# A change to a kernel

A Trainium2 kernel in raw Bass. Each change is traced through the code before it is run; then its result is given, and at the end why.

## The inputs

From the reference program:

~~~python
D_MODEL = 1024
BATCH = 1
SEQ = 256
DEPTH = 1
DEC_BATCH = 8
DEC_SEQ = 4
PAST_LEN = 2048
PAGE_SIZE = 128
D_MIX = D_MODEL
GLA_WIDTH = D_MIX // 2
GLA_HEADS = 4
GLA_DV = GLA_WIDTH // GLA_HEADS
GLA_KDIM = GLA_WIDTH // 2
GLA_DK = GLA_KDIM // GLA_HEADS
GLA_LOWRANK = 16
GLA_NORMALIZER = 16.0
HGRN_WIDTH = D_MIX - GLA_WIDTH
HGRN_EXPAND = 128
HGRN_HEADS = HGRN_WIDTH // HGRN_EXPAND
HGRN_DK = HGRN_EXPAND
HGRN_FDIM = HGRN_HEADS * HGRN_DK
HGRN_DV = HGRN_WIDTH // HGRN_HEADS
D_IN = 2 * GLA_KDIM + 2 * GLA_WIDTH + GLA_LOWRANK + 2 * HGRN_FDIM + 2 * HGRN_WIDTH
CHUNK = 64
N_EXPERTS = 32
TOP_K = 4
D_FF = D_MODEL
SWIGLU_LIMIT = 7.0
SWIGLU_ALPHA = 1.702
MOE_BLOCK = 128
PLE_DIM = 256
EPS = 1e-6
kernel_name = 'hymba_gla_hgrn2_moe_ple_step'
_drawn_inputs = setup_inputs
def setup_inputs(seed: int = 0) -> dict:
    key = jax.random.key(seed)
    ks = jax.random.split(key, 25)
    f32 = jnp.float32
    def nrm(k, shape, scale):
        return jax.random.normal(k, shape, f32) * scale
    return {
        'x_prompt': nrm(ks[0], (BATCH, SEQ, D_MODEL), 1.0),
        'x_sample': nrm(ks[1], (DEC_BATCH, DEC_SEQ, D_MODEL), 1.0),
        'p_prompt': nrm(ks[2], (DEPTH, BATCH, SEQ, PLE_DIM), 1.0),
        'p_sample': nrm(ks[3], (DEPTH, DEC_BATCH, DEC_SEQ, PLE_DIM), 1.0),
        'state_gla': nrm(ks[4], (DEPTH, DEC_BATCH, GLA_HEADS, GLA_DK, GLA_DV), 0.5),
        'state_hgrn': nrm(ks[5], (DEPTH, DEC_BATCH, HGRN_HEADS, HGRN_DK, HGRN_DV), 0.5),
        'g_mix': 1.0 + nrm(ks[6], (DEPTH, D_MODEL), 0.1),
        'w_in': nrm(ks[7], (DEPTH, D_MODEL, D_IN), D_MODEL ** -0.5),
        'w_gk2': nrm(ks[8], (DEPTH, GLA_LOWRANK, GLA_KDIM), GLA_LOWRANK ** -0.5),
        'b_gk2': nrm(ks[9], (DEPTH, GLA_KDIM), 0.1),
        'gn_gla': 1.0 + nrm(ks[10], (DEPTH, GLA_DV), 0.1),
        'lb_logits': nrm(ks[11], (DEPTH + 1, HGRN_FDIM), 0.1),
        'gn_hgrn': 1.0 + nrm(ks[12], (DEPTH, HGRN_DV), 0.1),
        'w_out': nrm(ks[13], (DEPTH, D_MIX, D_MODEL), D_MIX ** -0.5),
        'g_ffn': 1.0 + nrm(ks[14], (DEPTH, D_MODEL), 0.1),
        'w_router': nrm(ks[15], (DEPTH, D_MODEL, N_EXPERTS), D_MODEL ** -0.5),
        'b_router': nrm(ks[16], (DEPTH, N_EXPERTS), 0.01),
        'w_gu': nrm(ks[17], (DEPTH, N_EXPERTS, D_MODEL, 2 * D_FF), D_MODEL ** -0.5),
        'b_gu': nrm(ks[18], (DEPTH, N_EXPERTS, 2 * D_FF), 0.02),
        'w_dn': nrm(ks[19], (DEPTH, N_EXPERTS, D_FF, D_MODEL), D_FF ** -0.5),
        'b_dn': nrm(ks[20], (DEPTH, N_EXPERTS, D_MODEL), 0.02),
        'g_ple': 1.0 + nrm(ks[21], (DEPTH, D_MODEL), 0.1),
        'w_ple_gate': nrm(ks[22], (DEPTH, D_MODEL, D_MODEL), D_MODEL ** -0.5),
        'w_ple_proj': nrm(ks[23], (DEPTH, PLE_DIM, D_MODEL), PLE_DIM ** -0.5),
        'g_final': 1.0 + nrm(ks[24], (D_MODEL,), 0.1),
    }
def setup_inputs(seed=0):
    import zlib
    import numpy as np
    out = dict(_drawn_inputs(seed))
    spreads = {}
    factors = {'b_gu': 6.013, 'b_dn': 6.925, 'g_ple': 3.56}
    for name, (base, spread) in spreads.items():
        noise = np.random.default_rng([zlib.crc32(name.encode()), seed]).standard_normal(out[name].shape)
        drawn = base * np.exp(spread * noise) if base else spread * noise
        out[name] = __import__('jax').numpy.asarray(drawn.astype(out[name].dtype))
    for name, factor in factors.items():
        out[name] = (out[name] * factor).astype(out[name].dtype)
    return out
~~~

## The kernel

This version passes the check below. Parts that the changes do not touch are left out, as marked.

~~~python
from contextlib import ExitStack
import concourse.bass as bass
from concourse import mybir
F32 = mybir.dt.float32
I32 = mybir.dt.int32
U32 = mybir.dt.uint32
ALU = mybir.AluOpType
ACT = mybir.ActivationFunctionType
AX_X = mybir.AxisListType.X
P = 128
BANK = 512
EPS = 1e-6
SLOTS = 64
SWIGLU_LIMIT = 7.0
SWIGLU_ALPHA = 1.702
GLA_NORMALIZER = 16.0
CHUNK = 64
class Links:
    def __init__(self, eng, sem, base=0):
        self.eng, self.sem, self.base, self.n = eng, sem, base, 0
    def add(self, ins):
        self.n += 1
        ins.then_inc(self.sem, 1)
    def wait(self):
        self.eng.wait_ge(self.sem, self.base + self.n)
def build(nc, io, out):
    D = io["x_prompt"].shape[2]
    L = io["x_prompt"].shape[1]
    SB, SL = io["x_sample"].shape[:2]
    S = SB * SL
    T = L + S
    E = io["w_router"].shape[2]
    FF = io["w_dn"].shape[2]
    PLE = io["w_ple_proj"].shape[1]
    GH, GK, GV = io["state_gla"].shape[2:]
    HH, HK, HV = io["state_hgrn"].shape[2:]
    RANK = io["w_gk2"].shape[1]
    KD = D // P
    KF = FF // P
    TT = L // P
    NT = TT + 1
    NCH = L // CHUNK
    PAIRS = GH * GK // P
    HEADS = GH + HH
    KU = PAIRS + HH
    TOPK = 4
    BLOCKS = -(-T // SLOTS)
# ... lines 48 to 50 left out
    G = 4
# ... lines 52 to 60 left out
    NG = len(group_cols)
    Z_Q1, Z_K1, Z_Q2, Z_F2, Z_V, Z_I2, Z_G1, Z_G2 = 0, 2, 4, 8, 12, 16, 20, 24
    NZ = NG * G
    WSLOTS = 4
    UNITS = KD + KF // 2
    UCOLS = 2 * FF
    assert 2 * FF == 2 * D
    with ExitStack() as ctx:
        def sb(name, shape, dt=F32):
            return ctx.enter_context(nc.sbuf_tensor(name, shape, dt))
        def sem(name):
            return ctx.enter_context(nc.semaphore(name))
        ring = sb("ring", [P, UNITS * UCOLS])
        at = [0]
        def carve(*dims):
            n = 1
            for d in dims:
                n *= d
            v = ring[:, at[0]:at[0] + n]
            at[0] += n
            if len(dims) == 1:
                return v
            names = "abcd"[:len(dims)]
            return v.rearrange("p (" + " ".join(names) + ") -> p " + " ".join(names),
                               **{k: d for k, d in zip(names, dims)})
# ... lines 86 to 112 left out
        wst = sb("wst", [P, WSLOTS, KD, P])
# ... lines 114 to 123 left out
        QUAD = 4
# ... lines 125 to 154 left out
        NV = 4 * KD + PAIRS + 2 * HH + 2
        vec_rows = sb("vec_rows", [NV, P])
        vecT = sb("vecT", [P, NV])
        V_MIX, V_FFN, V_PLE, V_FIN, V_BGK = 0, KD, 2 * KD, 3 * KD, 4 * KD
        V_LB = V_BGK + PAIRS
        V_GN = V_LB + 2 * HH
# ... lines 161 to 190 left out
        ps = ctx.enter_context(nc.psum_tensor("ps", [P, 8, BANK], F32))
# ... lines 192 to 219 left out
        w_loaded = [sem(f"w_loaded{i}") for i in range(WSLOTS)]
        z_done = sem("z_done")
        z_copied = sem("z_copied")
# ... lines 223 to 241 left out
        o_done = sem("o_done")
        o_copied = sem("o_copied")
        osq_ready = sem("osq_ready")
        oss_ready = sem("oss_ready")
        orinv_ready = sem("orinv_ready")
        o_ready = sem("o_ready")
# ... lines 248 to 250 left out
        smp_ready = sem("smp_ready")
# ... lines 252 to 257 left out
        s0_stored = sem("s0_stored")
        sp_stored = sem("sp_stored")
        h_done = sem("h_done")
# ... lines 261 to 280 left out
        u_loaded = [sem(f"u_loaded{i}") for i in range(UNITS + 2)]
        u_used = sem("u_used")
# ... lines 283 to 315 left out
        ov_y_copied = sem("ov_y_copied")
        ov_st_done = sem("ov_st_done")
        ov_st_copied = sem("ov_st_copied")
        ov_cb_done = sem("ov_cb_done")
        ov_added = sem("ov_added")
        pg_done = sem("pg_done")
        pg_sig = sem("pg_sig")
        out_copied = [sem(f"out_copied{t}") for t in range(NT)]
        out_stored = sem("out_stored")
        block = ctx.enter_context(nc.Block())
        LOOP_G = 5
        LATE = LOOP_G * G
        SQ_LAST = 1 + KD + KD // 2
        SUM_BANK = (7, 0, 7)
        P_BANK = (0, 1, 5, 0, 1, 0, 1, 0)
        O_BANK = (2, 3, 2, 3, 0, 1, 2, 3)
        O_SUMS = (4, 0)
        CB_BANK = (6, 7, 4, 5)
        LAST_BANK = (0, 6, 2, 4)
        XG_BANK = (2, 3, 6, 7)
        PAIRS_E = E // 2
        CB_ALL = (PAIRS_E - 1) * (KD // 2)
        U_ALL = E * UNITS
        def unit_src(e, c):
            if c < KD:
                return io["w_gu"][0, e, c * P:(c + 1) * P, :]
            c = 2 * (c - KD)
            return io["w_dn"][0, e, c * P:(c + 2) * P, :].rearrange("(c p) n -> p c n", p=P)
        slots = [ring[:, c * UCOLS:(c + 1) * UCOLS] for c in range(UNITS)]
        slots.append(vmask[:].rearrange("p i b v -> p (i b v)"))
        slots.append(acc[:].rearrange("p c t -> p (c t)")[:, 0:UCOLS])
        V_SLOT, A_SLOT = UNITS, UNITS + 1
        PP0 = E - KD
        slot_of, before, turn = [], [], []
        queue = [(i, None) for i in range(UNITS + 2)]
        for u in range(U_ALL):
            i, prev = queue.pop(0)
            if i == A_SLOT and u >= (PP0 - 2) * UNITS:
                i, prev = queue.pop(0)
            turn.append(slot_of.count(i) + 1)
            slot_of.append(i)
            before.append(prev)
            queue.append((i, u))
        last_use = {i: u for u, i in enumerate(slot_of)}
        assert last_use[A_SLOT] < PP0 * UNITS
        pg_slots = sorted((i for i in range(UNITS)), key=lambda i: last_use[i])[0:KD // 2]
        def weights(e, c):
            return slots[slot_of[e * UNITS + c]]
        def wait_weights(eng, e, c):
            u = e * UNITS + c
            eng.wait_ge(u_loaded[slot_of[u]], 16 * turn[u])
        def as_unit(v, c):
            return v if c < KD else v.rearrange("p (c n) -> p c n", c=2)
        def unit_dst(c):
            return as_unit(slots[c], c)
        def most_rows(eng):
            eng.wait_ge(cnt_ready, 1)
            return eng.value_load(cnt_i[0:1, E:E + 1], min_val=0, max_val=T)
        def overflow_blocks(eng, most, body, after=None):
            n = eng.alloc_register(f"blocks_{eng.engine.name}")
            eng.reg_mov(n, 0)
            with eng.If(most > SLOTS):
                with eng.Fori(0, E) as e:
                    c = eng.value_load(cnt_i[0:1, bass.ds(e, 1)], min_val=0, max_val=T)
                    with eng.Fori(1, BLOCKS) as j:
                        with eng.If(c > j * SLOTS):
                            body(eng.snap(n, min_val=0, max_val=E * BLOCKS), e, j)
                            eng.reg_add(n, n, 1)
                if after:
                    after(eng.snap(n, min_val=1, max_val=E * BLOCKS))
        @block.sync
        def _(sp):
            cols = [(io["w_in"], c0 + j * P) for c0 in group_cols for j in range(G)]
            cols += [(io["w_out"], j * P) for j in range(KD)]
            def load_cols(i):
                w, c0 = cols[i]
                if i >= WSLOTS:
                    last = i - WSLOTS
                    if last < NZ:
                        sp.wait_ge(z_done, last + 1)
                    else:
                        sp.wait_ge(h_done, last - NZ + 1)
                sp.dma_start(wst[:, i % WSLOTS], w[0, :, c0:c0 + P].rearrange("(c p) n -> p c n", p=P)) \
                    .then_inc(w_loaded[i % WSLOTS], 16)
            def state_dram(gla, hgrn, u):
                if u < PAIRS:
                    return gla[0][:, 2 * u:2 * u + 2].rearrange("b h k v -> (h k) b v")
                return hgrn[0][:, u - PAIRS].rearrange("b k v -> k b v")
            def load_state(u):
                sp.dma_start(states[u], state_dram(io["state_gla"], io["state_hgrn"], u)).then_inc(state_loaded[u], 16)
            for i in range(LATE + G):
                load_cols(i)
                if i == G:
                    sp.wait_ge(bgu_loaded, 16)
                    sp.dma_start(b_dn, io["b_dn"][0]).then_inc(bdn_loaded, 16)
                if i == NZ // 2:
                    for u in range(2):
                        load_state(u)
            sp.wait_ge(att_done, HEADS)
            for u in range(2, KU):
                load_state(u)
# ... lines 417 to 419 left out
            sp.dma_start(out[2][0, 0].rearrange("(u h) k v -> (h k) u v", h=2), s_hist[:, 0:PAIRS, NCH - 1, :]) \
                .then_inc(sp_stored, 16)
            sp.dma_start(out[3][0, 0].rearrange("h k v -> k h v"), s_hist[:, PAIRS:KU, NCH - 1, :]).then_inc(sp_stored, 16)
            def store_state(u):
                sp.wait_ge(su_used, u + 1 if u < PAIRS else HH + u + 1)
                sp.dma_start(state_dram(out[4], out[5], u), states[u]).then_inc(s0_stored, 16)
            for i in range(2):
                load_cols(NZ + i)
            for u in range(PAIRS):
                store_state(u)
            for i in range(2, G):
                load_cols(NZ + i)
            for u in range(PAIRS, KU):
                store_state(u)
            sp.wait_ge(su_done, 3)
            sp.wait_ge(o_ready, HEADS)
            sp.wait_ge(sp_stored, 16 * 2)
            sp.wait_ge(s0_stored, 16 * KU)
            for c in range(UNITS):
                if c < KD - WSLOTS:
                    load_cols(NZ + WSLOTS + c)
                sp.dma_start(unit_dst(c), unit_src(0, c)).then_inc(u_loaded[slot_of[c]], 16)
            for u in range(UNITS, U_ALL):
                e, c = u // UNITS, u % UNITS
                if u == A_SLOT:
                    sp.wait_ge(h_done, KD)
                if before[u] is not None:
                    sp.wait_ge(u_used, before[u] + 1)
                sp.dma_start(as_unit(weights(e, c), c), unit_src(e, c)).then_inc(u_loaded[slot_of[u]], 16)
            most = most_rows(sp)
            def load_block(n, e, j):
                sp.wait_ge(u_used, U_ALL)
                sp.wait_ge(ov_sel, n * 2 + 1)
                for c in range(UNITS):
                    sp.dma_start(unit_dst(c), unit_src(e, c)).then_inc(u_loaded[c], 16)
            def reload_last(n):
                sp.wait_ge(ov_added, n * KD)
                sp.dma_start(unit_dst(UNITS - 1), unit_src(E - 1, UNITS - 1)).then_inc(u_loaded[UNITS - 1], 16)
            overflow_blocks(sp, most, load_block, reload_last)
            for c in range(KD // 2):
                sp.wait_ge(u_used, last_use[pg_slots[c]] + 1)
                sp.dma_start(slots[pg_slots[c]].rearrange("p (c n) -> p c n", c=2),
                             io["w_ple_gate"][0, 2 * c * P:(2 * c + 2) * P, :].rearrange("(c p) n -> p c n", p=P)) \
                    .then_inc(w_loaded[c], 16)
            for half in range(2):
                sp.wait_ge(out_copied[1], half + 1)
# ... lines 466 to 471 left out
        def _(pool):
            lk = Links(pool, pool_link)
            lk.add(pool.memset(ident[:], 0.0))
            lk.add(pool.memset(ones[:], 1.0))
            lk.add(pool.memset(reset[:], 1.0))
            lk.add(pool.memset(maskf, 1.0))
            lk.add(pool.memset(seqmask[:], 1.0))
            lk.add(pool.memset(eps[:], EPS))
            lk.add(pool.memset(bgu[:], 0.0))
            lk.add(pool.iota(iota_i, pattern=[[1, BLOCKS * SLOTS]], base=1, channel_multiplier=0))
            lk.wait()
            pool.affine_select(out=ident[:], in_=ident[:], compare_op=ALU.not_equal, fill=1.0, base=0,
                               pattern=[[-1, P]], channel_multiplier=1).then_inc(consts_ready, 1)
            pool.dma_start(bgu[0:E, :], io["b_gu"][0]).then_inc(bgu_loaded, 16)
            pool.affine_select(out=upper[:], in_=ones[:], compare_op=ALU.is_gt, fill=0.0, base=0,
                               pattern=[[1, P]], channel_multiplier=-1).then_inc(consts_ready, 1)
            pool.memset(reset[:, 0:L].rearrange("p (n c) -> p n c", c=CHUNK)[:, :, 0:1], 0.0).then_inc(consts_ready, 1)
            pool.memset(reset[:, L:T].rearrange("p (n c) -> p n c", c=SL)[:, :, 0:1], 0.0).then_inc(consts_ready, 1)
            lk.add(pool.affine_select(out=maskf, in_=maskf, compare_op=ALU.is_ge, fill=0.0, base=0,
                                      pattern=[[1, P + 32]], channel_multiplier=-1))
            lk.wait()
            lk.add(pool.memset(maskf[0:CHUNK, CHUNK:P], 0.0))
            lk.add(pool.affine_select(out=maskf[0:32, P:P + 32], in_=ones[0:32, 0:32], compare_op=ALU.is_ge, fill=0.0,
                                      base=0, pattern=[[1, 32]], channel_multiplier=-1))
            lk.wait()
            lk.add(pool.affine_select(out=maskf[0:32, P:P + 32], in_=maskf[0:32, P:P + 32], compare_op=ALU.is_ge,
                                      fill=0.0, base=0, pattern=[[-SL, 32 // SL], [0, SL]], channel_multiplier=1))
            lk.add(pool.affine_select(out=seqmask[:], in_=seqmask[:], compare_op=ALU.is_ge, fill=0.0, base=0,
                                      pattern=[[-SL, SB]], channel_multiplier=1))
            lk.wait()
            pool.affine_select(out=seqmask[:], in_=seqmask[:], compare_op=ALU.is_ge, fill=0.0, base=SL - 1,
                               pattern=[[SL, SB]], channel_multiplier=-1).then_inc(consts_ready, 1)
            pool.wait_ge(consts_ready, 5)
            for j in range(4):
                pool.dma_start(smask[j * S:(j + 1) * S, :], seqmask[:]).then_inc(smask_loaded, 16)
            pool.tensor_copy(maski[:], maskf).then_inc(consts_ready, 1)
            pool.wait_ge(consts_ready, 6)
            for j in range(1, 4):
                pool.dma_start(maski[j * S:(j + 1) * S, P:P + S], maski[0:S, P:P + S]).then_inc(smask_loaded, 16)
            pool.tensor_copy(iota1[:], iota_i).then_inc(consts_ready, 1)
            pool.memset(qr_pad, 0.0).then_inc(consts_ready, 1)
            pool.memset(qb_pad, 0.0).then_inc(consts_ready, 1)
            pool.memset(idx8[:], 0).then_inc(consts_ready, 1)
            pool.memset(top8[:], 0.0).then_inc(consts_ready, 1)
            pool.memset(rankp[:], 0.0).then_inc(rows_zeroed, 1)
            pool.wait_ge(rows_zeroed, 1)
            pool.wait_ge(qk_ready, 1)
            pool.memset(att, 0.0).then_inc(att_zeroed, 1)
            pool.memset(kend_tok, 0.0).then_inc(att_zeroed, 1)
            pool.wait_ge(smask_loaded, 16 * 7)
            pool.wait_ge(v_copied, NT)
            for i in range(2):
                pool.tensor_tensor(vmask[:, i], v_smp[:, i].unsqueeze(1).to_broadcast([P, SB, P]),
                                   smask[:].unsqueeze(2).to_broadcast([P, SB, P]), ALU.mult).then_inc(vm_ready, 1)
            pool.wait_ge(ss_ready, 2)
            pool.memset(tok[32:64, TT, :], 0.0).then_inc(tok_zeroed, 1)
            pool.wait_ge(tok_zeroed, 1)
            pool.memset(tok[64:P, TT, :], 0.0).then_inc(tok_zeroed, 1)
        @block.scalar
        def _(act):
# ... lines 532 to 551 left out
            def inv_rms(k):
                act.preload_act_table_set("natural_log_exp_and_others")
                act.wait_ge(ss_ready, k + 1)
                to, src = (slice(0, E), slice(E, 2 * E)) if k == 1 else (slice(0, P), slice(0, P))
                lk.add(act.activation(lnbuf[to], ps[src, SUM_BANK[k], 0:T], ACT.Ln, bias=eps[src, 0:1], scale=1.0 / D))
                lk.wait()
                act.activation(rinv[to], lnbuf[to], ACT.Exp, scale=-0.5).then_inc(rinv_ready, 1)
# ... lines 559 to 571 left out
            def copy_groups(g0, g1):
                with act.Fori(g0, g1) as g:
                    for j in range(G):
                        act.wait_ge(z_done, g * G + (j + 1))
                        act.copy(z[:, bass.ds(g * G + j, 1), :], ps[:, j:j + 1, 0:T]).then_inc(z_copied, 1)
            act.wait_ge(z_copied, G)
            copy_groups(1, 3)
            act.wait_ge(z_copied, 3 * G)
            act.activation(e_q[:, 2:6, :], z[:, Z_Q2:Z_Q2 + G, :], ACT.Sigmoid).then_inc(sig_ready, 1)
            act.activation(e_k[:, 2:6, :], z[:, Z_F2:Z_F2 + G, :], ACT.Sigmoid).then_inc(sig_ready, 1)
# ... lines 582 to 588 left out
            copy_groups(3, 4)
            act.wait_ge(d3_ready, 1)
            act.activation(e_end, lam, ACT.Exp).then_inc(e_ready, 1)
            copy_groups(4, 5)
            act.wait_ge(z_copied, LATE)
            act.activation(acc[:, 0:G, :], z[:, Z_I2:Z_I2 + G, :], ACT.Sigmoid).then_inc(sig_ready, 1)
            def copy_late(i, bank):
                act.wait_ge(z_done, LATE + i + 1)
                act.copy(z[:, LATE + i, :], ps[:, bank, 0:T]).then_inc(z_copied, 1)
            for i in range(G):
                copy_late(i, (6, 7, 0, 1)[i])
            act.wait_ge(z_copied, LATE + G)
            act.wait_ge(v_ready, 1)
            act.activation(acc[:, 0:G, :], z[:, Z_G1:Z_G1 + G, :], ACT.Sigmoid).then_inc(sig_ready, 1)
            def heads_rinv(i):
                act.wait_ge(oss_ready, 4 * (i + 1))
                a = osq[:, 4 * i:4 * (i + 1), :]
                lk.add(act.activation(a, ps[:, O_SUMS[i]:O_SUMS[i] + 4, 0:T], ACT.Ln, bias=eps[:, 0:1], scale=1.0 / P))
                lk.wait()
                act.activation(a, a, ACT.Exp, scale=-0.5).then_inc(orinv_ready, 1)
            def copy_heads(*heads):
                for h in heads:
                    act.wait_ge(o_done, h + 1)
                    act.copy(o_raw[:, h, :], ps[:, O_BANK[h], 0:T]).then_inc(o_copied, 1)
                    act.activation(osq[:, h, :], ps[:, O_BANK[h], 0:T], ACT.Square).then_inc(osq_ready, 1)
            for i in (4, 5):
                copy_late(i, i - 4)
            copy_heads(0, 1)
            for i in (6, 7):
                copy_late(i, i - 6)
            act.wait_ge(z_copied, NZ)
            act.activation(z[:, Z_G2:Z_G2 + G, :], z[:, Z_G2:Z_G2 + G, :], ACT.Sigmoid).then_inc(sig_ready, 1)
            copy_heads(2, 3, 4, 5)
            heads_rinv(0)
            copy_heads(6, 7)
            heads_rinv(HEADS // 4 - 1)
            for c in range(KD):
                act.wait_ge(h_ready, c + 1)
                act.activation(squares[:, c, :], hT[:, c, :], ACT.Square).then_inc(sq_ready, 1)
            inv_rms(1)
            act.wait_ge(rc_done, 1)
            act.copy(rcol[:, 0:TT], ps[:, 1, 0:TT * P:P]).then_inc(rc_copied, 1)
            act.copy(rcol[0:S, TT:NT], ps[0:S, 1, TT * P:TT * P + 1]).then_inc(rc_copied, 1)
            act.wait_ge(rc_copied, 2)
            for t, (t0, n) in enumerate(tiles):
                act.wait_ge(xn_done, t + 1)
                act.activation(tok[0:n, t, :], ps[0:n, 2 + 2 * t:4 + 2 * t, :].rearrange("p b n -> p (b n)"), ACT.Copy,
                               scale=rcol[0:n, t:t + 1]).then_inc(xn_copied, 1)
            act.wait_ge(pk_ready, 1)
            act.activation(pk[:], pk[:], ACT.Exp).then_inc(pk_exp, 1)
            act.wait_ge(gateT_done, 1)
            act.copy(gateT, ps[0:E, 0, 0:T]).then_inc(gateT_copied, 1)
            def copy_gathered(g, j):
                act.wait_ge(xg_done, QUAD * g + j + 1)
                bank = XG_BANK[j] if g == 0 else 2
                act.copy(xsT[g % 2][:, 2 * j:2 * j + 2].rearrange("p c x s -> p (c x s)"), ps[:, bank, :]).then_inc(xs_copied, 1)
            def copy_rows(e):
                act.wait_ge(u_used, (e + 1) * UNITS)
                to = y2[e // 2 % 2][(e % 2) * SLOTS:(e % 2 + 1) * SLOTS]
                for half in range(2 if e < E - 1 else 1):
                    act.copy(to[:, half * BANK:(half + 1) * BANK], ps[half * SLOTS:(half + 1) * SLOTS, 5, :]).then_inc(yr_copied, 1)
# ... lines 650 to 714 left out
        def _(pe):
            def mm(o, lhsT, rhs, start, stop):
                return pe.matmul(o, lhsT, rhs, start=start, stop=stop, skip_group_check=True)
            def unit(h):
                return h // 2 if h < GH else h - GH + PAIRS
# ... lines 720 to 728 left out
            def project_chunk(j, a):
                for c in range(KD):
                    if a is acc and j == 0:
                        pe.wait_ge(xg0_ready, c + 1)
                    ins = mm(ps[:, j, 0:T], wst[:, j, c, :], a[:, c, :], c == 0, c == KD - 1)
                ins.then_inc(z_done, 1)
            pe.wait_ge(xT_copied_a, KD // 2)
            pe.wait_ge(xT_copied_v, KD // 2)
            for j in range(G):
                pe.wait_ge(w_loaded[j], 16)
                project_chunk(j, acc)
                if j == 0:
# ... lines 741 to 755 left out
            with pe.Fori(1, LOOP_G) as g:
                for j in range(G):
                    pe.wait_ge(w_loaded[j], 16 * (g + 1))
                    pe.wait_ge(z_copied, g * G + (j + 1 - G))
                    project_chunk(j, aT)
            pe.wait_ge(small_loaded, 16 * 2)
# ... lines 762 to 766 left out
            ins.then_inc(pT_done, 1)
            def project_late(i, bank):
                pe.wait_ge(w_loaded[i % G], 16 * (LOOP_G + i // G + 1))
                for c in range(KD):
                    ins = mm(ps[:, bank, 0:T], wst[:, i % G, c, :], aT[:, c, :], c == 0, c == KD - 1)
                ins.then_inc(z_done, 1)
            pe.wait_ge(qk_ready, 1)
            pe.wait_ge(z_copied, LATE)
            for t in range(TT):
                for u in range(KU):
# ... lines 777 to 797 left out
            for h in range(HEADS):
# ... lines 799 to 806 left out
                mm(ps[r, b, L:T], e_k[:, u, L:T], q[:, L:T], True, True).then_inc(att_done, 1)
            pe.wait_ge(z_copied, LATE + 2)
            k = 0
            for u in range(KU):
                if u == 3:
                    pe.wait_ge(att_masked, HEADS)
                    project_late(2, 0)
                if u == 5:
# ... lines 815 to 825 left out
            def q_decayed(h):
                return qb_pad[:, unit(h), h % 2, :] if h < GH else e_b[:, unit(h), :]
            pe.wait_ge(z_copied, LATE + G)
            for i in range(2):
                for h in range(4 * i, 4 * i + 4):
# ... lines 831 to 836 left out
                ins.then_inc(si_done, 1)
            def head_out(h):
                u, qb, b = unit(h), q_decayed(h), O_BANK[h]
                r = slice((h % 4) * S, (h % 4 + 1) * S)
                for t in range(TT):
                    mm(ps[:, b, t * P:(t + 1) * P], tok[:, t, h * P:(h + 1) * P], att[:, h, t * P:(t + 1) * P], t == 0, False)
                mm(ps[:, b, L:T], v_smp[r, h // 4, :], att[r, h, L:T], False, False)
                for n in range(1, NCH):
                    mm(ps[:, b, n * CHUNK:(n + 1) * CHUNK], s_hist[:, u, n - 1, :], qb[:, n * CHUNK:(n + 1) * CHUNK], False, False)
                mm(ps[:, b, L:T], smp[:, h // 4, :], ident[:, (h % 4) * S:(h % 4 + 1) * S], False, True).then_inc(o_done, 1)
            def state_products(half):
                for j in range(HH):
                    r = slice(j * S, (j + 1) * S)
                    ins = mm(ps[:, 4 + j, :], kend_smp[r, 1, :],
                             vmask[r, 1, half * 4:half * 4 + 4, :].rearrange("p b v -> p (b v)"), True, True)
                ins.then_inc(su_done, 1)
            def head_sums(i):
                for h in range(4 * i, 4 * i + 4):
                    pe.wait_ge(osq_ready, h + 1)
                    pe.wait_ge(o_copied, h + 1)
                    mm(ps[:, O_SUMS[i] + h % 4, 0:T], ones[:], osq[:, h, :], True, True).then_inc(oss_ready, 1)
            pe.wait_ge(s_ready, 1)
            pe.wait_ge(vm_ready, 2)
            for half in range(2):
                for h in range(GH):
                    r, k = slice(h * S, (h + 1) * S), slice((h % 2) * GK, (h % 2 + 1) * GK)
                    ins = mm(ps[k, 4 + 2 * (h // 2) + half, :], kend_smp[r, 0, k],
                             vmask[r, 0, half * 4:half * 4 + 4, :].rearrange("p b v -> p (b v)"), True, True)
            ins.then_inc(su_done, 1)
            pe.wait_ge(smp_ready, 1)
            project_late(4, 0)
            project_late(5, 1)
            pe.wait_ge(smp_ready, 2)
            head_out(0)
            head_out(1)
            pe.wait_ge(su_used, PAIRS)
            state_products(0)
            for i in (6, 7):
                pe.wait_ge(z_copied, LATE + i - 1)
                project_late(i, i - 6)
            for h in (2, 3):
                pe.wait_ge(o_copied, h - 1)
                pe.wait_ge(osq_ready, h - 1)
                head_out(h)
            pe.wait_ge(su_used, PAIRS + HH)
            state_products(1)
            for h in (4, 5):
                pe.wait_ge(z_copied, LATE + h + 3)
                head_out(h)
            pe.wait_ge(su_used, PAIRS + 2 * HH)
            head_sums(0)
            for h in (6, 7):
                head_out(h)
            head_sums(1)
            def stream_chunk(c):
                pe.wait_ge(sq_ready, 1 + c + 1)
                pe.wait_ge(xg_ready, c + 1)
                ins = mm(ps[E:2 * E, SUM_BANK[1], 0:T], ones[:, 0:E], squares[:, c, :], c == 0, c == KD - 1)
                if c == KD - 1:
                    ins.then_inc(ss_ready, 1)
                ins = mm(ps[0:E, 1, 0:T], w_rt[:, c, :], aT[:, c, :], c == 0, c == KD - 1)
                if c == KD - 1:
                    ins.then_inc(lg_done, 1)
            def project_out(c, h0, h1):
                for h in range(h0, h1):
                    ins = mm(ps[:, 4 + c % 4, 0:T], wst[:, (NZ + c) % WSLOTS, h, :], acc[:, h, :], h == 0, h == HEADS - 1)
                return ins
            pe.wait_ge(o_ready, HEADS // 2)
            pe.wait_ge(orinv_ready, 1)
            for c in range(4):
                pe.wait_ge(w_loaded[(NZ + c) % WSLOTS], 16 * (NG + 1))
                project_out(c, 0, HEADS // 2)
            pe.wait_ge(o_ready, HEADS)
            pe.wait_ge(orinv_ready, 2)
            for c in range(4):
                project_out(c, HEADS // 2, HEADS).then_inc(h_done, 1)
            for c in range(4, KD):
                pe.wait_ge(w_loaded[(NZ + c) % WSLOTS], 16 * (NG + 2))
                pe.wait_ge(h_ready, c - 3)
                project_out(c, 0, HEADS).then_inc(h_done, 1)
                stream_chunk(c - 4)
            for c in range(KD - 4, KD):
# ... lines 919 to 928 left out
            def rinv_columns(bank):
                for t, (t0, n) in enumerate(tiles):
                    ins = pe.transpose(ps[0:n, bank, t * P:t * P + E], rinv[0:E, t0:t0 + n], ident[0:E, 0:E])
                ins.then_inc(rc_done, 1)
# ... lines 933 to 952 left out
            def halves(bank, lhsT, rhs0, rhs1, start, stop):
                mm(ps[0:SLOTS, bank, :], lhsT, rhs0, start, stop)
                return mm(ps[SLOTS:P, bank, :], lhsT, rhs1, start, stop)
# ... lines 956 to 969 left out
            def combine(p, c, bank):
                ins = mm(ps[:, bank, 0:T], y2[p % 2][:, c * P:(c + 1) * P], selT[:], True, p > 0)
                if p == 0:
                    ins = mm(ps[:, bank, 0:T], b_dn[:, c * P:(c + 1) * P], gateT, False, True)
                return ins
            def combine_half(p, half):
                pe.wait_ge(yr_copied, 4 * p + 4)
                pe.wait_ge(st_copied, p + 1)
                if 4 * p + 2 * half:
                    pe.wait_ge(rows_added, 4 * p + 2 * half)
                if half:
                    pe.wait_ge(yr_copied, 4 * p + 6)
                for i in (2, 3, 0, 1):
                    ins = combine(p, 4 * half + i, CB_BANK[i])
                    if i % 2:
                        ins.then_inc(cb_done, 1)
            def bias(e):
                pe.wait_ge(ehot_ready, e + 1)
                for b in range(2):
                    halves(b, ehot[:], bgu[:, b * FF:b * FF + BANK], bgu[:, b * FF + BANK:(b + 1) * FF], True, False)
            def gate_up(e, c):
                wait_weights(pe, e, c)
                if e % QUAD == 0 and c % 2 == 0:
                    pe.wait_ge(xs_copied, e + c // 2 + 1)
                for b in range(2):
                    w, w0 = weights(e, c), b * FF
                    ins = halves(b, xsT[e // QUAD % 2][:, c, e % QUAD, :], w[:, w0:w0 + BANK], w[:, w0 + BANK:w0 + FF],
                                 False, c == KD - 1)
                ins.then_inc(u_used, 1)
            for c in range(4):
                gather_chunk(0, c)
            for e in range(E):
# ... lines 1002 to 1025 left out
                for c in range(KF // 2):
                    wait_weights(pe, e, KD + c)
                    for k in range(2):
# ... lines 1029 to 1031 left out
                        ins = halves(5, hidT[:, x0:x0 + SLOTS], w[:, w0:w0 + BANK], w[:, w0 + BANK:w0 + D],
                                     kc == 0, kc == KF - 1)
                    ins.then_inc(u_used, 1)
                    if c == 1 and e % 2 == 1:
                        pe.wait_ge(selg_ready, g + 1)
# ... lines 1037 to 1040 left out
                    if c == 2 and e >= PP0:
                        i = e - PP0
                        if i == 0:
                            pe.wait_ge(u_used, last_use[A_SLOT] + 1)
                        for k in range(PLE // P):
                            ins = mm(ps[:, 4, 0:T], w_pp[:, k, i * P:(i + 1) * P], pT[:, k, :], k == 0, k == PLE // P - 1)
# ... lines 1047 to 1050 left out
            def extra_block(n, e, j):
# ... lines 1052 to 1066 left out
                for c in range(KD):
                    x0 = (c % (KD // 2)) * P + (c // (KD // 2)) * SLOTS
                    pe.wait_ge(u_loaded[c], n * 16 + 16 * (turn[last_use[c]] + 1))
                    for b in range(2):
                        w0 = c * UCOLS + b * FF
# ... lines 1072 to 1082 left out
                for c in range(KF // 2):
                    pe.wait_ge(u_loaded[KD + c], n * 16 + 16 * (turn[last_use[KD + c]] + 1))
                    for k in range(2):
                        kc = 2 * c + k
# ... lines 1087 to 1110 left out
            def final_chunk(c):
                pe.wait_ge(fin_ready, c + 1)
                for t, (t0, n) in enumerate(tiles):
                    if t < TT or c < KD // 2:
                        b = (6, 2, 4)[t] + c // 4
                        pe.transpose(ps[0:n, b, (c % 4) * P:(c % 4 + 1) * P], fin[:, c, t0:t0 + n], ident[:])
            def final_sums(c, start, stop):
                for t, (t0, n) in enumerate(tiles):
                    ins = mm(ps[0:n, 5, t:t + 1], squares[:, c, t0:t0 + n], ones[:, 0:1], start and t == 0, stop)
                return ins
            for c in range(KD):
                if c >= 2:
                    pe.wait_ge(pg_scaled, (0, 0, 0, 1, 2, 4, 5, 6)[c])
                for k in range(KD):
                    if c == 0:
                        if k % 2 == 0:
                            pe.wait_ge(w_loaded[k // 2], 16 * (NG + 3))
                        pe.wait_ge(xg_ready, KD + k + 1)
                    ins = mm(ps[:, P_BANK[c], 0:T], slots[pg_slots[k // 2]][:, (k % 2) * D + c * P:(k % 2) * D + (c + 1) * P], aT[:, k, :], k == 0, k == KD - 1)
# ... lines 1130 to 1148 left out
        def _(dve):
# ... lines 1150 to 1156 left out
            for c in range(KD):
                if c % 2 == 0:
                    dve.wait_ge(xT_copied_a, c // 2 + 1)
                else:
                    dve.wait_ge(xT_copied_v, c // 2 + 1)
                dve.tensor_scalar(acc[:, c, :], hT[:, c, :], vecT[:, V_MIX + c:V_MIX + c + 1], None, ALU.mult).then_inc(xg0_ready, 1)
            l0, l1 = vecT[:, V_LB:V_LB + HH], vecT[:, V_LB + HH:V_LB + 2 * HH]
            lk.add(dve.tensor_tensor(lbt[:, 0], l0, l1, ALU.max))
# ... lines 1165 to 1171 left out
            for j in range(G):
                dve.wait_ge(z_done, j + 1)
                dve.tensor_tensor(z[:, j, :], ps[:, j, 0:T], rinv[:], ALU.mult).then_inc(z_copied, 1)
            dve.wait_ge(gs_done, 1)
            for u in range(PAIRS):
# ... lines 1177 to 1192 left out
            dve.wait_ge(sig_ready, 2)
            dve.wait_ge(z_copied, 3 * G)
            q2, f2 = z[:, Z_Q2:Z_Q2 + HH, :], z[:, Z_F2:Z_F2 + HH, :]
            lk.add(dve.tensor_tensor(q2, q2, e_q[:, PAIRS:KU, :], ALU.mult))
# ... lines 1197 to 1206 left out
            def by_chunk(a):
                return ((a[:, :, 0:L].rearrange("p u (n c) -> p u n c", c=CHUNK), NCH, CHUNK),
                        (a[:, :, L:T].rearrange("p u (n c) -> p u n c", c=SL), SB, SL))
# ... lines 1210 to 1237 left out
            for t, (t0, n) in enumerate(tiles):
# ... lines 1239 to 1247 left out
                if t == 0:
                    dve.wait_ge(sig_ready, 3)
                    dve.wait_ge(z_copied, LATE)
                    i2 = z[:, Z_I2:Z_I2 + HH, :]
                    dve.tensor_tensor(i2, i2, acc[:, 0:G, :], ALU.mult).then_inc(v_ready, 1)
# ... lines 1253 to 1284 left out
            for i in range(2):
# ... lines 1286 to 1289 left out
                lk.wait()
                dve.tensor_reduce(smp[:, i, :], smp_tmp.rearrange("p b v -> p v b"), AX_X, ALU.add).then_inc(smp_ready, 1)
                dve.wait_ge(smp_ready, i + 1)
            def decay_state(u):
                st = states[u]
                lk.add(dve.tensor_tensor(st, st, dec[:, u, NCH:NCH + SB].unsqueeze(2).to_broadcast([P, SB, P]), ALU.mult))
            def head_norm(h):
                dve.wait_ge(orinv_ready, h // 4 + 1)
                gn = vecT[:, V_GN + (h >= GH):V_GN + (h >= GH) + 1]
                lk.add(dve.scalar_tensor_tensor(o_raw[:, h, :], o_raw[:, h, :], gn, osq[:, h, :], ALU.mult, ALU.mult))
                lk.wait()
                dve.tensor_tensor(acc[:, h, :], o_raw[:, h, :], z[:, Z_G1 + h, :], ALU.mult).then_inc(o_ready, 1)
            for u in range(PAIRS):
                decay_state(u)
# ... lines 1304 to 1323 left out
            for h in range(HEADS // 2, HEADS):
                head_norm(h)
            dve.wait_ge(o_ready, HEADS)
            for c in range(KD):
                dve.wait_ge(h_done, c + 1)
                dve.tensor_tensor(hT[:, c, :], hT[:, c, :], ps[:, 4 + c % 4, 0:T], ALU.add).then_inc(h_ready, 1)
                dve.wait_ge(h_ready, c + 1)
                dve.tensor_scalar(aT[:, c, :], hT[:, c, :], vecT[:, V_FFN + c:V_FFN + c + 1], None, ALU.mult).then_inc(xg_ready, 1)
            dve.wait_ge(lg_done, 1)
            dve.wait_ge(rinv_ready, 2)
# ... lines 1334 to 1374 left out
            def select(g):
                dve.tensor_tensor(sel[:], iota1[:, 0:SLOTS].unsqueeze(1).unsqueeze(1).to_broadcast([P, NT, QUAD, SLOTS]),
                                  rankp[:, :, g * QUAD:(g + 1) * QUAD].unsqueeze(3).to_broadcast([P, NT, QUAD, SLOTS]),
                                  ALU.is_equal).then_inc(sel_ready, 1)
            def hot(e):
                dve.tensor_copy(ehot[:], ident[:, e:e + 1].to_broadcast([P, SLOTS])).then_inc(ehot_ready, 1)
            def add_half(p, half):
                k = 4 * p + 2 * half
                if k:
                    dve.wait_ge(rows_added, k)
                dve.wait_ge(cb_done, k + 1)
                a = hT[:, 4 * half + 2:4 * half + 4, :]
                dve.tensor_tensor(a, a, ps[:, CB_BANK[2]:CB_BANK[2] + 2, 0:T], ALU.add).then_inc(rows_added, 1)
                dve.wait_ge(cb_done, k + 2)
                a = hT[:, 4 * half:4 * half + 2, :]
                dve.tensor_tensor(a, a, ps[:, CB_BANK[0]:CB_BANK[0] + 2, 0:T], ALU.add).then_inc(rows_added, 1)
# ... lines 1391 to 1471 left out
            def finish(c):
                dve.wait_ge(pg_sig, c + 1)
                lk.add(dve.tensor_tensor(pgt[:, c % 2], pgt[:, c % 2], acc[:, c, :], ALU.mult))
                lk.wait()
                dve.tensor_tensor(hT[:, c, :], hT[:, c, :], pgt[:, c % 2], ALU.add).then_inc(h3_ready, 1)
                dve.wait_ge(h3_ready, c + 1)
                dve.tensor_scalar(fin[:, c, :], hT[:, c, :], vecT[:, V_FIN + c:V_FIN + c + 1], None, ALU.mult) \
                    .then_inc(fin_ready, 1)
            def add_square(c):
                dve.wait_ge(sq_ready, SQ_LAST + c + 1)
                if c > 1:
                    dve.wait_ge(sq_summed, c)
                dve.tensor_tensor(squares[:, 0, :], squares[:, 0, :], squares[:, c, :], ALU.add).then_inc(sq_summed, 1)
# ... lines 1485 to 1500 left out
_INS = ["x_prompt", "x_sample", "p_prompt", "p_sample", "state_gla", "state_hgrn", "g_mix", "w_in", "w_gk2", "b_gk2",
        "gn_gla", "lb_logits", "gn_hgrn", "w_out", "g_ffn", "w_router", "b_router", "w_gu", "b_gu", "w_dn", "b_dn",
        "g_ple", "w_ple_gate", "w_ple_proj", "g_final"]
def kernel(**inputs):
# ... lines 1505 to 1508 left out
    arrays, io = {}, {}
    for name in _INS:
        a = np.ascontiguousarray(inputs[name])
        arrays[f"in_{name}"] = a
        io[name] = nc.dram_tensor(f"in_{name}", a.shape, mybir.dt.from_np(a.dtype), kind="ExternalInput").ap()
# ... lines 1514 to 1516 left out
    out = [nc.dram_tensor(f"out_{i}", tuple(s), F32, kind="ExternalOutput").ap() for i, s in enumerate(shapes)]
# ... lines 1518 to 1521 left out
~~~

## The check

Each version is built for the chip and then run in the instruction-level simulator with its race detector on. The run must end, and the outputs must be finite and agree with the reference within bounds. A version can fail by a data race, a semaphore race, a deadlock, NaN or inf, wrong values, a read of memory that it has not written, or a refusal by the build. The simulator fills memory that was never written with NaN and refuses most reads of bytes that still belong to an earlier tile. The race detector takes semaphore waits and drains, with what follows from them, as order. Queue order serves between TensorE's matmuls and transposes, except in the row-tile case below; on another engine it does not order a compute instruction's write after an earlier compute instruction's read, whatever the distance. It also counts as data races, when nothing orders them, two engines on one PSUM bank and 32-partition quadrant, reads included; two matmuls from different row tiles of one tiling mode into one bank and quadrant; and two Pool instructions in which different Q7 cores both read or both write the same 16 partitions, the cores being counted from each operand's start partition. A wait on an engine's compute instruction covers its earlier compute instructions. Most reads of SBUF or PSUM bytes last written under another tensor's name are refused, padding included.

## Change 1, to the kernel above

~~~diff
--- before.py
+++ after.py
@@ -328,7 +328,7 @@
         SQ_LAST = 1 + KD + KD // 2
         SUM_BANK = (7, 0, 7)
         P_BANK = (0, 1, 5, 0, 1, 0, 1, 0)
-        O_BANK = (2, 3, 2, 3, 0, 1, 2, 3)
+        O_BANK = (2, 3, 2, 3, 2, 3, 2, 3)
         O_SUMS = (4, 0)
         CB_BANK = (6, 7, 4, 5)
         LAST_BANK = (0, 6, 2, 4)
@@ -347,7 +347,7 @@
         V_SLOT, A_SLOT = UNITS, UNITS + 1
         PP0 = E - KD
         slot_of, before, turn = [], [], []
-        queue = [(i, None) for i in range(UNITS + 2)]
+        queue = [(i, None) for i in (V_SLOT, 8, 9, 10, 11, 6, 7, 0, 1, 2, 3, 4, 5, A_SLOT)]
         for u in range(U_ALL):
             i, prev = queue.pop(0)
             if i == A_SLOT and u >= (PP0 - 2) * UNITS:
@@ -386,15 +386,11 @@
         @block.sync
         def _(sp):
             cols = [(io["w_in"], c0 + j * P) for c0 in group_cols for j in range(G)]
-            cols += [(io["w_out"], j * P) for j in range(KD)]
+            cols += [(io["w_out"], j * P) for j in range(WSLOTS)]
             def load_cols(i):
                 w, c0 = cols[i]
                 if i >= WSLOTS:
-                    last = i - WSLOTS
-                    if last < NZ:
-                        sp.wait_ge(z_done, last + 1)
-                    else:
-                        sp.wait_ge(h_done, last - NZ + 1)
+                    sp.wait_ge(z_done, i - WSLOTS + 1)
                 sp.dma_start(wst[:, i % WSLOTS], w[0, :, c0:c0 + P].rearrange("(c p) n -> p c n", p=P)) \
                     .then_inc(w_loaded[i % WSLOTS], 16)
             def state_dram(gla, hgrn, u):
@@ -432,19 +428,21 @@
             for u in range(PAIRS, KU):
                 store_state(u)
             sp.wait_ge(su_done, 3)
-            sp.wait_ge(o_ready, HEADS)
-            sp.wait_ge(sp_stored, 16 * 2)
-            sp.wait_ge(s0_stored, 16 * KU)
-            for c in range(UNITS):
-                if c < KD - WSLOTS:
-                    load_cols(NZ + WSLOTS + c)
-                sp.dma_start(unit_dst(c), unit_src(0, c)).then_inc(u_loaded[slot_of[c]], 16)
-            for u in range(UNITS, U_ALL):
+            for u in range(UNITS + 2):
                 e, c = u // UNITS, u % UNITS
-                if u == A_SLOT:
+                if u == 1:
+                    sp.wait_ge(o_done, HEADS)
+                    sp.wait_ge(sp_stored, 16 * 2)
+                if slot_of[u] == 6:
+                    sp.wait_ge(s0_stored, 16 * KU)
+                if slot_of[u] == 0:
+                    sp.wait_ge(o_ready, HEADS)
+                if slot_of[u] == A_SLOT:
                     sp.wait_ge(h_done, KD)
-                if before[u] is not None:
-                    sp.wait_ge(u_used, before[u] + 1)
+                sp.dma_start(as_unit(weights(e, c), c), unit_src(e, c)).then_inc(u_loaded[slot_of[u]], 16)
+            for u in range(UNITS + 2, U_ALL):
+                e, c = u // UNITS, u % UNITS
+                sp.wait_ge(u_used, before[u] + 1)
                 sp.dma_start(as_unit(weights(e, c), c), unit_src(e, c)).then_inc(u_loaded[slot_of[u]], 16)
             most = most_rows(sp)
             def load_block(n, e, j):
@@ -601,6 +599,7 @@
             act.wait_ge(v_ready, 1)
             act.activation(acc[:, 0:G, :], z[:, Z_G1:Z_G1 + G, :], ACT.Sigmoid).then_inc(sig_ready, 1)
             def heads_rinv(i):
+                act.preload_act_table_set("natural_log_exp_and_others")
                 act.wait_ge(oss_ready, 4 * (i + 1))
                 a = osq[:, 4 * i:4 * (i + 1), :]
                 lk.add(act.activation(a, ps[:, O_SUMS[i]:O_SUMS[i] + 4, 0:T], ACT.Ln, bias=eps[:, 0:1], scale=1.0 / P))
@@ -611,20 +610,23 @@
                     act.wait_ge(o_done, h + 1)
                     act.copy(o_raw[:, h, :], ps[:, O_BANK[h], 0:T]).then_inc(o_copied, 1)
                     act.activation(osq[:, h, :], ps[:, O_BANK[h], 0:T], ACT.Square).then_inc(osq_ready, 1)
-            for i in (4, 5):
-                copy_late(i, i - 4)
-            copy_heads(0, 1)
-            for i in (6, 7):
-                copy_late(i, i - 6)
+            for k in range(3):
+                copy_late(G + k, k % 2)
+                copy_heads(2 * k, 2 * k + 1)
+            heads_rinv(0)
+            copy_late(G + 3, 1)
+            copy_heads(6, 7)
             act.wait_ge(z_copied, NZ)
             act.activation(z[:, Z_G2:Z_G2 + G, :], z[:, Z_G2:Z_G2 + G, :], ACT.Sigmoid).then_inc(sig_ready, 1)
-            copy_heads(2, 3, 4, 5)
-            heads_rinv(0)
-            copy_heads(6, 7)
             heads_rinv(HEADS // 4 - 1)
             for c in range(KD):
                 act.wait_ge(h_ready, c + 1)
                 act.activation(squares[:, c, :], hT[:, c, :], ACT.Square).then_inc(sq_ready, 1)
+                if c + WSLOTS < KD:
+                    act.wait_ge(h_done, c + 1)
+                    act.dma_start(wst[:, (NZ + c) % WSLOTS],
+                                  io["w_out"][0, :, (c + WSLOTS) * P:(c + WSLOTS + 1) * P].rearrange("(c p) n -> p c n", p=P)) \
+                        .then_inc(w_loaded[(NZ + c) % WSLOTS], 16)
             inv_rms(1)
             act.wait_ge(rc_done, 1)
             act.copy(rcol[:, 0:TT], ps[:, 1, 0:TT * P:P]).then_inc(rc_copied, 1)
@@ -863,30 +865,30 @@
                     ins = mm(ps[k, 4 + 2 * (h // 2) + half, :], kend_smp[r, 0, k],
                              vmask[r, 0, half * 4:half * 4 + 4, :].rearrange("p b v -> p (b v)"), True, True)
             ins.then_inc(su_done, 1)
+            def two_heads(h):
+                for i in (h, h + 1):
+                    if h:
+                        pe.wait_ge(o_copied, i - 1)
+                        pe.wait_ge(osq_ready, i - 1)
+                    head_out(i)
             pe.wait_ge(smp_ready, 1)
             project_late(4, 0)
+            pe.wait_ge(smp_ready, 2)
+            two_heads(0)
             project_late(5, 1)
-            pe.wait_ge(smp_ready, 2)
-            head_out(0)
-            head_out(1)
             pe.wait_ge(su_used, PAIRS)
             state_products(0)
-            for i in (6, 7):
-                pe.wait_ge(z_copied, LATE + i - 1)
-                project_late(i, i - 6)
-            for h in (2, 3):
-                pe.wait_ge(o_copied, h - 1)
-                pe.wait_ge(osq_ready, h - 1)
-                head_out(h)
+            two_heads(2)
+            pe.wait_ge(z_copied, LATE + 5)
+            project_late(6, 0)
             pe.wait_ge(su_used, PAIRS + HH)
             state_products(1)
-            for h in (4, 5):
-                pe.wait_ge(z_copied, LATE + h + 3)
-                head_out(h)
+            two_heads(4)
             pe.wait_ge(su_used, PAIRS + 2 * HH)
             head_sums(0)
-            for h in (6, 7):
-                head_out(h)
+            pe.wait_ge(z_copied, LATE + 6)
+            project_late(7, 1)
+            two_heads(6)
             head_sums(1)
             def stream_chunk(c):
                 pe.wait_ge(sq_ready, 1 + c + 1)
~~~

### Trace

1. Hunks in order.
 - `O_BANK` heads 4 and 5 move from PSUM banks 0, 1 to 2, 3.
 - `queue` starts at `V_SLOT`, then 8..11, 6, 7, 0..5, `A_SLOT`. This touches `slot_of`, `before`, `turn`, `last_use`, `pg_slots`.
 - SP `cols` keeps four w_out loads, and the `h_done` wait leaves `load_cols`.
 - The SP expert prologue becomes one loop of 14 with waits per slot (`o_done`, `sp_stored`, `s0_stored`, `o_ready`, `h_done`).
 - `heads_rinv` gains a table preload.
 - ACT interleaves `copy_late` and `copy_heads`, and issues the last four w_out loads into `wst`.
 - PE gets `two_heads` and a new order. The waits `LATE + i - 1` and `LATE + h + 3` on `z_copied` go, replaced by `LATE + 5` and `LATE + 6`.

2. Constants. `UNITS = KD + KF // 2` = 8 + 4 = 12, so `V_SLOT` is 12 and `A_SLOT` 13. The columns run up to `Z_G2` = 24 plus 4, so NZ = 28, NG = 7, LATE = 20. PAIRS = 256/128 = 2, HH = 4, HEADS = 8.

3. Queue. Trip u = 0 takes slot 12, u = 1..4 take 8..11, u = 5, 6 take 6, 7, u = 7..12 take 0..5, u = 13 takes 13. Each has `before` None, so the second SP loop starting at u = 14 always finds an integer: at u = 14 slot 12 returns with `before` = 0 and the wait is `u_used >= 1`. Is the turn arithmetic still right? `turn` counts the slot's uses, and `wait_weights` uses 16 times it. `as_unit(weights(e, c), c)` gives the source shape for either unit kind, and every slot is 2048 columns. For u = 12, 13, e is 1 and c is 0, 1, which are w_gu rows. These agree. The waits of `extra_block` use `turn[last_use[c]] + 1`, which follows the new tables; the rest of `extra_block` is left out.

4. w_out loads. SP brings in columns 28..31, waiting for `z_done` 25..28. Each `w_loaded` then stands at 16 * 8, matching `16 * (NG + 1)`. ACT at c = 0..3 waits for `h_ready` c + 1 and `h_done` c + 1, so the matmuls reading `wst[:, c]` are finished, and its load takes the semaphore to 16 * 9, matching `16 * (NG + 2)`. The PLE gate loads raise it to 16 * 10 = `16 * (NG + 3)`, after `u_used` waits that lie past PE's earlier waits. Does ACT's loop block PE? At c = 4 PE needs `h_ready` 1 and the load ACT issued after `h_ready` 1, neither of which needs h_done 5. Nothing cyclic here. An ACT-issued DMA is a hardware-generated one, legal by the Trainium skill's DMA page.

5. SP prologue. u = 0 overwrites `vmask` after `su_done >= 3`, the last of the state products that read it. The first ring loads need `o_done` 8 and `sp_stored` 32; slots 6 and 7 need `s0_stored`; slots 0..5 need `o_ready` 8; `acc` needs `h_done` 8, the last matmul to read `acc` as rhs. Which carved tensor sits in which ring slot is in lines 86 to 112, left out, so the split over slots cannot be decided here.

6. Head outputs on PE. Heads 0 and 1 write banks 2, 3 after `smp_ready` 2. `two_heads(2)` waits for `o_copied` and `osq_ready` of 1 then 2, so head 2 overwrites bank 2 once head 0 is both copied and squared. Heads 4, 5 wait for 3, 4 and heads 6, 7 for 5, 6. Bank reuse by the heads is guarded on both readers.

7. Late projections. Late 4 goes to bank 0, late 5 to bank 1. Late 6 to bank 0 waits for `z_copied >= LATE + 5`, the copy of late 4. Late 7 to bank 1 waits for `LATE + 6`. ACT's order by hand:
 - k = 0: `copy_late(4, 0)`, heads 0, 1.
 - k = 1: `copy_late(5, 1)`, heads 2, 3.
 - k = 2: `copy_late(6, 0)`, heads 4, 5.
 - then `heads_rinv(0)`, `copy_late(7, 1)`, heads 6, 7.
 
 LATE + 6 counts late 5, so the write of late 7 is safe. Both engines' orders are consistent: PE's `head_sums(0)` needs only heads 0..3, and late 7 comes after it, as in ACT. DVE's printed lines make no loop, but its lines 1304 to 1323 are left out.

8. `head_sums(1)` reuses those same banks: `ps[:, O_SUMS[i] + h % 4, 0:T]` with `O_SUMS[1]` = 0 puts heads 4, 5, 6, 7 in banks 0, 1, 2, 3. What protects the late copies there?
 - h = 4, bank 0: waits for `osq_ready` 5 and `o_copied` 5. Head 4's copy stands after `copy_late(6, 0)` on ACT, so late 6 is read out.
 - h = 5, bank 1: waits for `osq_ready` 6 and `o_copied` 6. Head 5's square is the last instruction of trip k = 2. `copy_late(7, 1)` stands after it, and after `heads_rinv(0)`. The wait therefore says nothing about bank 1 having been read.
 - h = 6 waits for 7, which would cover late 7, but it comes after the write of h = 5.

9. Is there another edge? PE's instructions between `project_late(7, 1)` and that matmul are `two_heads(6)`, with waits of at most 6 on `o_copied` and `osq_ready`, and h = 4 with waits of 5. The last `z_copied` wait is `LATE + 6`, one short of the 27 that late 6 gives and two short of the 28 that late 7 gives. `su_used` 10 is waited for before late 7 is projected. The removed `pe.wait_ge(z_copied, LATE + h + 3)` at h = 5 was the wait for 28 that covered bank 1 formerly. No printed line restores it.

10. Consequence. ACT's `act.copy(z[:, LATE + i, :], ps[:, bank, 0:T])` with i = 7 reads bank 1, all quadrants, columns 0..T, while PE's sum for head 5 writes the same cells. ACT waits for `z_done` 28, which orders the read after the projection only. ACT also has to run Ln and Exp over four heads in `heads_rinv(0)` first, which makes the overlap or even an overwritten gate plausible. The Trainium skill's PSUM page says the hardware does not arbitrate such a collision between TensorE and ScalarE.

11. Remaining places. For banks 2, 3 in `head_sums(1)`, h = 6 waits for head 6's square and h = 7 for head 7's, so both readers are done. `heads_rinv(1)` waits for `oss_ready` 8. The table preload adds no operand. DVE `head_norm` for heads 4..7 waits for `orinv_ready` 2, issued after the G2 sigmoid on ACT.

12. Weighing. The unordered pair on bank 1 exists on every schedule, since no wait ties `copy_late(7, 1)` to the head 5 sum, and the detector reports missing order rather than bad timing. Wrong gate values could follow, but the conflict would be met first. The unseen ring layout and DVE lines are lesser possibilities. The forecast is a data race on PSUM bank 1.

Verdict before the run: it fails with a data race (chance of passing: 4 in 100).

### Result

The version failed with a data race.

~~~text
PsumBankConflict: PSUM bank conflict (core 0): PE WRITE(ps) and the earlier Activation READ(ps) both use PSUM bank 1, partitions 0-31, and nothing orders them: the earlier instruction is Activation instruction #75 and engine PE is only synchronized with Activation instructions through #72.
Prior Instruction I-1268 : ACT TensorCopy wait:S[z_done]>=28 out=[dt.float32@ring_set+7776:[[24576, 128], [1, 288]]] in=[dt.float32@ps_set+512:[[4096, 128], [1, 288]]]  update:S[z_copied]++1
Current Instruction I-2281 :  PE Matmult wait:S[o_copied]>=6 out=[dt.float32@ps_set+512:[[4096, 128], [1, 288]]] in=[dt.float32@ring_set+9504:[[24576, 128], [1, 288]], dt.float32@ones_set:[[128, 128], [1, 128]]] start_tensor_calc=True stop_tensor_calc=True tile_size=(128, 128) tile_position=(0, 0)  update:S[oss_ready]++1
~~~

## Trying a fix

Step 8 found it: PE I-2281, the head 5 sum waiting `o_copied` 6, writes bank 1; Activation #75, I-1268, is `copy_late(7, 1)`, while PE is synchronized only through #72. The repair here is to restore the wait for `z_copied` 28 that step 9 misses.

~~~diff
--- before.py
+++ after.py
@@ -890,4 +890,5 @@
             project_late(7, 1)
             two_heads(6)
+            pe.wait_ge(z_copied, NZ)
             head_sums(1)
             def stream_chunk(c):
~~~

`z_copied` reaches 28 only with the copy of late 7, so the bank 1 sum now follows its read. The copy needs `z_done` 28 and `oss_ready` 4, both given by PE before the new wait, so no cycle arises. Banks 0, 2 and 3 are already covered. The remaining risk is a second fault: the new SP prologue overwrites ring slots under separate waits, and the carved layout is left out. Chance of passing: 80 in 100.

The patched version passed the check.

The run confirms the cure: with `pe.wait_ge(z_copied, NZ)` the version passes, though the patched version was not run on a chip. The wait stands before all of `head_sums(1)`, so the head 4 sum in bank 0, already covered by its own waits, also waits for the copy of late 7. That overlap is given up; the rest of the change is kept. The pass also covers the new SP prologue, in the simulator only.

## Why change 1 failed

The deciding rule is in the check: two engines on one PSUM bank and quadrant need an order, reads included. The Trainium skill's PSUM page agrees that TensorE and ScalarE must be kept apart there, since the hardware does not arbitrate. Before the change, `pe.wait_ge(z_copied, LATE + h + 3)` at h = 5 stood ahead of `head_sums(1)`. Nothing orders the pair on a chip either, so a collision or overwritten gate columns can follow there; not run.

The trace in hindsight. Steps 8 and 9 decided it, and they hold. The doubts about the ring layout in step 5 and the unseen DVE lines in step 7 rested on left-out code; the pass of the patched version, which leaves both as they were, settles them for the simulator.

To carry over. When copies out of PSUM are reordered on one engine, check that each later access by another engine to the same bank and quadrant is ordered after the moved copy. A wait that counts the copy or a later compute instruction of the copying engine gives that order, directly or through other waits. List also what each removed wait used to cover.
